# A change to a kernel

A Trainium2 kernel in Tile. Each change is traced through the code before it is run; then its result is given, and at the end why.

## The inputs

From the reference program:

~~~python
D_MODEL = 2048
BATCH = 1
SEQ = 256
DEPTH = 1
MIX_WIDTH = D_MODEL // 2
N_BRANCHES = 3
EPS = 1e-6
CHUNK = 128
GM_WIDTH = MIX_WIDTH
GM_GROUP_CH = 128
GM_GROUPS = GM_WIDTH // GM_GROUP_CH
S5_WIDTH = MIX_WIDTH
S5_GROUP_CH = 16
S5_GROUPS = S5_WIDTH // S5_GROUP_CH
S5_STATE = 64
DT_MIN = 1e-3
DT_MAX = 1e-1
SB_WIDTH = MIX_WIDTH
SB_HEAD_DIM = 128
SB_HEADS = SB_WIDTH // SB_HEAD_DIM
SB_BLOCK = 128
PROJ_COLS = 2 * GM_WIDTH + S5_WIDTH + 3 * SB_WIDTH + N_BRANCHES * D_MODEL
D_FF = 4 * D_MODEL
CHUNK_2 = 64
D_A = 768
K_A = 31
POOL_WINDOWS = (2, 4, 8, 16)
N_POOL_GROUPS = 4
POOL_GROUP = 128
D_B = N_POOL_GROUPS * POOL_GROUP
D_C = 768
K_C = 3
D_IN = 2 * D_A + D_B + 3 * D_C
N_BRANCH = 3
D_FF_2 = 4 * D_MODEL
_first_inputs = second_inputs
_narrow_inputs = second_inputs
_drawn_inputs = setup_inputs
def setup_inputs(seed=0):
    out = dict(first_inputs(seed))
    for name, value in second_inputs(seed + 1).items():
        if name != "x":
            out[name + "_2"] = value
    return out
def setup_inputs(seed=0):
    import zlib
    import numpy as np
    out = dict(_drawn_inputs(seed))
    spreads = {}
    factors = {'gm_norm_g': 3.339,
     's5_lambda_re': 64.0,
     's5_lambda_im': 30.184,
     's5_log_dt': 30.168,
     's5_b_re': 42.136,
     's5_b_im': 42.216,
     's5_c_re': 41.984,
     's5_c_im': 41.72,
     's5_b_glu': 29.852}
    for name, (base, spread) in spreads.items():
        noise = np.random.default_rng([zlib.crc32(name.encode()), seed]).standard_normal(out[name].shape)
        drawn = base * np.exp(spread * noise) if base else spread * noise
        out[name] = __import__('jax').numpy.asarray(drawn.astype(out[name].dtype))
    for name, factor in factors.items():
        out[name] = (out[name] * factor).astype(out[name].dtype)
    return out
~~~

## The kernel

This version passes the check below. Parts that the changes do not touch are left out, as marked.

~~~python
import math
from contextlib import ExitStack
import numpy as np
import concourse.bass as bass
import concourse.tile as tile
from concourse import mybir
from concourse._compat import with_exitstack
F32 = mybir.dt.float32
F32R = mybir.dt.float32r
I32 = mybir.dt.int32
AF = mybir.ActivationFunctionType
ALU = mybir.AluOpType
PSUM = bass.MemoryType.PSUM
P = 128
T = 256
D = 2048
EPS = 1e-6
WIDE = ("gg", "ao", "bo", "co", "s5", "q", "k", "v", "wo", "mi", "mo", "o2", "up", "dn")
DEBUG = True
KT = D // P
SLOTS = 8
UW = SLOTS * P
UNIT_NS = SLOTS * 325
VEC = [
    ("g1", 16), ("b_gate", 48), ("gm_g", 8), ("lre", 32), ("lim", 32), ("ldt", 32),
    ("s5_d", 8), ("b_glu", 8), ("g2", 16), ("gf", 16), ("gmix", 16), ("b_gate2", 48),
    ("b_glu2", 12), ("wdwa", 186), ("bdwa", 6), ("lng", 6), ("lnb", 6), ("pscale", 4),
    ("wdwc", 18), ("gmlp", 16), ("gfin", 16),
]
VOFF = {}
_o = 0
for _n, _w in VEC:
    VOFF[_n] = _o
    _o += _w
VECW = _o
CST = [("ident", 128), ("tri", 128), ("ones", 128), ("mask", 384), ("causal", 128), ("poolr", 64)]
COFF = {}
_o = 0
for _n, _w in CST:
    COFF[_n] = _o
    _o += _w
CSTW = _o
POOL_W = (2, 4, 8, 16)
def plan():
    units = []
    def full(arr, col, key, kt=KT, k0=0):
        s = [(arr, k0 + k, col, key) for k in range(kt)]
        for i in range(0, kt, SLOTS):
            units.append(s[i:i + SLOTS])
    for m in range(8):
        full("w_in", 16 + m, ("s5", m))
    for m in range(8):
        full("w_in", 8 + m, ("gv", m))
    for h in range(8):
        full("w_in", 24 + h, ("q", h))
        full("w_in", 32 + h, ("k", h))
        full("w_in", 40 + h, ("v", h))
    for m in range(8):
        full("w_in", m, ("gu", m))
    def gate(n, m):
        full("w_in", 48 + 16 * n + m, ("ga%d" % n, m))
    for m in range(2):
        gate(0, m)
        gate(2, m)
    for m in range(16):
        if m >= 1 and m + 1 < 16:
            gate(0, m + 1)
            gate(2, m + 1)
        full("br0", m, ("br0", m), 8)
        full("br2", m, ("br2", m), 8)
    for m in range(3):
        gate(1, m)
    for m in range(8):
        full("w_glu", m, ("glu", m), 8)
    for m in range(16):
        if m >= 3:
            gate(1, m)
        full("br1", m, ("br1", m), 8)
    for m in range(16):
        full("w_out", m, ("wo", m))
    for f in range(2):
        for m in range(32):
            full("w_mlp_in", 32 * f + m, ("mi%d" % f, m))
        for m in range(16):
            full("w_mlp_out", m, ("mo%d" % f, m), 32, 32 * f)
    for j in range(6):
        full("w_in_2", 6 + j, ("zg", j))
        full("w_in_2", j, ("zv", j))
    for j in range(6):
        full("w_in_2", 22 + j, ("gc", j))
        full("w_in_2", 28 + j, ("xv", j))
        full("w_in_2", 16 + j, ("gb", j))
    for j in range(4):
        full("w_in_2", 12 + j, ("zb", j))
    flat = []
    def more(arr, col, key, kt):
        flat.extend((arr, k, col, key) for k in range(kt))
    def gates2(m):
        more("w_gate_2", 16 + m, ("gg1", m), KT)
        more("w_gate_2", 32 + m, ("gg2", m), KT)
    gates2(0)
    for m in range(16):
        if m + 1 < 16:
            gates2(m + 1)
        more("b_out", m, ("bo", m), 4)
        more("c_out", m, ("co", m), 6)
    more("w_gate_2", 0, ("gg0", 0), KT)
    for m in range(16):
        if m + 1 < 16:
            more("w_gate_2", m + 1, ("gg0", m + 1), KT)
        more("a_out", m, ("ao", m), 6)
    units += [flat[i:i + SLOTS] for i in range(0, len(flat), SLOTS)]
    for m in range(16):
        full("w_o_2", m, ("o2", m))
    for f in range(2):
        for m in range(32):
            full("w_up_2", 32 * f + m, ("up%d" % f, m))
        for m in range(16):
            full("w_down_2", m, ("dn%d" % f, m), 32, 32 * f)
    return units
def wide(key):
    return key[0][:2] in WIDE
class Body:
    def __init__(self, ctx, tc, wts, xT, vec, cst, bcmp, bpad, cpad, gmw, gmb, wgrp, out):
        self.ctx, self.tc, self.nc = ctx, tc, tc.nc
        self.wts, self.xT, self.vecd, self.cstd = wts, xT, vec, cst
        self.bcmp, self.bpad, self.cpad, self.gmw, self.gmb, self.wgrpd, self.out = bcmp, bpad, cpad, gmw, gmb, wgrp, out
        self.units = plan()
        self.vcost, self.acost, self.vlast = 0.0, 0.0, None
        self.late = []
        self.bgs = []
        self.n = 0
        self.pending = []
        self.names = 0
    def nm(self, s):
        self.names += 1
        return "%s_%d" % (s, self.names)
    def vadd(self, out, rate, fixed, *ins):
        n = 1
        for d in out.shape[1:]:
            n *= d
        self.vcost += n * rate + fixed
        if any(not isinstance(a, float) and a.tensor.name == self.vlast for a in ins):
            self.vcost += 125
        self.vlast = out.tensor.name
    def tt(self, out, a, b, op):
        self.nc.vector.tensor_tensor(out=out, in0=a, in1=b, op=op)
        self.vadd(out, 1.04, 70, a, b)
    def mul(self, out, a, b):
        self.tt(out, a, b, ALU.mult)
    def add(self, out, a, b):
        self.tt(out, a, b, ALU.add)
    def sub(self, out, a, b):
        self.tt(out, a, b, ALU.subtract)
    def ts(self, out, a, s1, op0, s2=None, op1=None):
        if op1 is None:
            self.nc.vector.tensor_scalar(out, a, s1, None, op0=op0)
        else:
            self.nc.vector.tensor_scalar(out, a, s1, s2, op0=op0, op1=op1)
        self.vadd(out, 0.52, 130, a)
    def stt(self, out, a, s, b, op0, op1):
        self.nc.vector.scalar_tensor_tensor(out=out, in0=a, scalar=s, in1=b, op0=op0, op1=op1)
        self.vadd(out, 1.04, 130, a, b)
    def aadd(self, out, fixed):
        n = 1
        for d in out.shape[1:]:
            n *= d
        self.acost += n * 0.83 + fixed
    def act(self, out, in_, func, **kw):
        self.nc.scalar.activation(out=out, in_=in_, func=func, **kw)
        self.aadd(out, 200 + 95 * sum(not isinstance(v, float) for v in kw.values()))
    def cp(self, out, in_):
        self.nc.scalar.copy(out, in_)
        self.aadd(out, 100)
    def mm(self, out, lhsT, rhs, start=True, stop=True):
        self.nc.tensor.matmul(out, lhsT, rhs, start=start, stop=stop)
    def tp(self, out, in_):
        self.nc.tensor.transpose(out, in_, self.C("ident"))
    def V(self, name, i=0, w=1):
        o = VOFF[name] + i
        return self.vec[:, o:o + w]
    def C(self, name):
        o = COFF[name]
        return self.cst[:, o:o + dict(CST)[name]]
    def b1(self, nm="b1"):
        if nm in ("zg", "pl", "va", "lo") and self.phlb is not None:
            return self.pc.tile([P, T], F32, tag="b1b", name=self.nm(nm), bufs=10)
        return self.pb1.tile([P, T], F32, tag="b1", name=self.nm(nm), bufs=self.nb1)
    def take(self, what, n=1):
        while self.free[what] < n:
            yield 1
        self.free[what] -= n
    def give(self, what, n=1):
        self.free[what] += n
    def bps(self):
        yield from self.take("bg")
        return self.pps.tile([P, 512], F32, tag="bg", name=self.nm("bg"), bufs=4)
    def hl(self, which="hl"):
        pool, n = (self.phl, self.nhl) if which == "hl" else (self.phlb, 16)
        return pool.tile([P, 2 * T], F32R, tag=which, name=self.nm(which), bufs=n)
    def hl_parts(self, v, which="hl", scale=None):
        t = self.hl(which)
        hi, lo = t[:, 0:T], t[:, T:2 * T]
        if scale is None:
            self.cp(hi, v)
            return t, lambda: self.sub(lo, v, hi.bitcast(F32))
        self.act(hi, v, AF.Copy, scale=scale)
        return t, lambda: self.stt(lo, v, scale, hi.bitcast(F32), ALU.mult, ALU.subtract)
    def to_hl(self, v, which="hl", scale=None):
        t, low = self.hl_parts(v, which, scale)
        self.late.append(low)
        return t
    def hl_gen(self, v, which="hl", scale=None):
        t, low = self.hl_parts(v, which, scale)
        yield 1
        low()
        return t
    def spawn(self, gen, last=False):
        self.bgs.append([gen, 0, last])
        self.bgs.sort(key=lambda e: e[2])
    def run_bg(self, credit, acredit=1e9, force=False, only=None):
        v0, a0 = self.vcost, self.acost
        for e in list(self.bgs):
            if only is not None and e[2] != only:
                continue
            while force or (e[1] <= self.n and self.vcost - v0 < credit and self.acost - a0 < acredit):
                try:
                    r = next(e[0])
                except StopIteration:
                    self.bgs.remove(e)
                    break
                if r:
                    e[1] = self.n + r
                    break
        return self.vcost - v0, self.acost - a0
    def need(self, d, k):
        i = 0
        while k not in d:
            if i == 0 and DEBUG:
                print("forced", k, "at unit", self.n)
            i += 1
            assert i < 2000, k
            self.run_bg(0, force=True, only=False if i < 300 else None)
        return d[k]
    def tokens(self, *src):
        ps = yield from self.bps()
        for i, x in enumerate(src):
            for h in range(2):
                self.mm(ps[:, 2 * i + h:2 * i + h + 1], x[:, 128 * h:128 * h + 128], self.C("ones")[:, 0:1])
        return ps[:, 0:2 * len(src)]
    def warm(self, func):
        t = self.ptk.tile([P, 4], F32, tag="warm", name=self.nm("wm"), bufs=1)
        self.nc.vector.memset(t, 1.0)
        self.act(t, t, func)
    def tok(self, n=2):
        return self.ptk.tile([P, 4], F32, tag="tk", name=self.nm("tk"), bufs=12)[:, 0:n]
    def rsqrt(self, v):
        t, y = self.tok(), self.tok()
        self.act(t, v, AF.Sqrt)
        yield 0
        self.nc.vector.reciprocal(y, t)
        self.vcost += 100
        for _ in range(2):
            self.mul(t, y, y)
            self.stt(t, t, -0.5, v, ALU.mult, ALU.mult)
            self.stt(y, t, 1.5, y, ALU.add, ALU.mult)
        return y
    def spread(self, y):
        ps = yield from self.bps()
        for h in range(2):
            self.mm(ps[:, 128 * h:128 * h + 128], y[:, h:h + 1].to_broadcast([P, P]), self.C("ident"))
        return ps[:, 0:T]
    def spread_sb(self, y, nm):
        ps = yield from self.spread(y)
        yield 1
        r = self.b1(nm)
        self.cp(r, ps)
        self.give("bg")
        return r
    def rstd(self, src, n, nm="r"):
        ps = yield from self.tokens(src)
        yield 1
        v = self.tok()
        self.ts(v, ps, 1.0 / n, ALU.mult, EPS, ALU.add)
        self.give("bg")
        y = yield from self.rsqrt(v)
        yield 1
        r = yield from self.spread_sb(y, nm)
        return r
    def ss_feed(self, key, v, first, scale=None):
        kw = {} if scale is None else {"scale": scale}
        if first:
            self.SS[key] = self.b1("ss")
            self.act(self.SS[key], v, AF.Square, **kw)
        else:
            t = self.b1("sq")
            self.act(t, v, AF.Square, **kw)
            self.late.append(lambda: self.add(self.SS[key], self.SS[key], t))
    def norm_gen(self, key, n=D):
        if key != "x":
            yield 1
        self.R[key] = yield from self.rstd(self.SS[key], n)
    def load(self, n):
        if n >= len(self.units):
            return
        t = self.pw.tile([P, UW], F32, tag="raw", name=self.nm("raw"), bufs=4)
        self.nc.sync.dma_start(out=t, in_=self.wts[n])
        self.raws[n] = t
    def split_hi(self, n):
        if n >= len(self.units):
            return
        raw = self.raws[n]
        hi = self.pw.tile([P, UW], F32R, tag="hi", name=self.nm("hi"), bufs=3)
        lo = self.pw.tile([P, UW], F32R, tag="lo", name=self.nm("lo"), bufs=3)
        self.nc.scalar.copy(hi, raw)
        self.w[n] = (hi, lo)
    def split_lo(self, n):
        if n >= len(self.units):
            return
        hi, lo = self.w[n]
        self.nc.vector.tensor_tensor(out=lo, in0=self.raws.pop(n), in1=hi.bitcast(F32), op=ALU.subtract)
        self.vlast = None
    def split(self, n):
        self.split_hi(n)
        self.split_lo(n)
    def matmuls(self, n):
        hi, lo = self.w.pop(n)
        for s, (_, k, _, key) in enumerate(self.units[n]):
            if key not in self.ps:
                self.ps[key] = [self.pps.tile([P, 2 * T], F32, tag="mm", name=self.nm("mm"), bufs=4), 0]
            ps, done = self.ps[key]
            total = self.total[key]
            x = self.rhs(key, k)
            wh, wl = hi[:, s * P:(s + 1) * P], lo[:, s * P:(s + 1) * P]
            last = done == total - 1
            if wide(key):
                self.mm(ps, wh, x, start=(done == 0), stop=False)
                self.mm(ps[:, T:2 * T], wl, x[:, 0:T], start=False, stop=last)
            else:
                self.mm(ps[:, 0:T], wh, x[:, 0:T], start=(done == 0), stop=False)
                self.mm(ps[:, 0:T], wh, x[:, T:2 * T], start=False, stop=False)
                self.mm(ps[:, 0:T], wl, x[:, 0:T], start=False, stop=last)
            self.ps[key][1] = done + 1
            if done == total - 1:
                self.pending.append((key, ps))
                del self.ps[key]
    def rhs(self, key, k):
        g = key[0]
        if g in ("s5", "q", "k", "v", "gv", "gu", "ga0", "ga1", "ga2"):
            return self.h1[k]
        if g == "br0":
            return self.need(self.ya, k)
        if g == "br2":
            return self.need(self.yc, k)
        if g == "br1":
            return self.yb[k]
        if g == "glu":
            return self.need(self.g5h, k)
        if g in ("wo", "o2"):
            return self.mg[k]
        if g[:2] in ("mi", "up"):
            return self.h2[k]
        if g[:2] in ("mo", "dn"):
            return self.ff[k % 32]
        if g in ("zg", "zv", "gc", "xv", "gb", "zb", "gg0", "gg1", "gg2"):
            return self.h3[k]
        return self.need({"ao": self.za, "bo": self.zb, "co": self.zc}[g], k)
    def take_low(self, key, ps):
        if not wide(key) or key[0][:2] in ("mo", "dn", "wo", "o2"):
            return None
        t = self.b1("lo")
        self.cp(t, ps[:, T:2 * T])
        return t
    def evac(self, key, ps, low):
        g, m = key
        if low is not None:
            self.add(low, low, ps[:, 0:T])
            ps = low
        elif not wide(key):
            ps = ps[:, 0:T]
        getattr(self, "ev_" + g.rstrip("0123456789") if g not in ("s5", "o2") else "ev_" + g)(g, m, ps)
    def scale_ready(self, key):
        g = key[0]
        if g in ("s5", "q", "k", "v", "gv", "gu", "ga0", "ga1", "ga2"):
            return "x" in self.R
        if g[:2] in ("mi", "up"):
            return {"mi": "h2", "up": "h4"}[g[:2]] in self.R
        if g[0] == "z" or g[:2] in ("gc", "xv", "gb", "gg"):
            return "h3" in self.R
        return True
    def scaled(self, ps, r, nm):
        t = self.b1(nm)
        self.mul(t, ps, self.need(self.R, r))
        return t
    def add_both(self, x, ps):
        self.add(x, x, ps[:, 0:T])
        self.add(x, x, ps[:, T:2 * T])
    def ev_s5(self, g, m, ps):
        r = self.need(self.R, "x")
        self.mul(self.u5[:, m].rearrange("p (i c) -> p c i", c=64), ps.rearrange("p (c i) -> p c i", i=4),
                 r.rearrange("p (c i) -> p c i", i=4))
        self.s5_ready = m + 1
    def ev_q(self, g, m, ps):
        self.qkv[g, m] = self.scaled(ps, "x", "q")
    ev_k = ev_q
    def ev_v(self, g, m, ps):
        self.ev_q(g, m, ps)
        self.spawn(self.attention(m))
    def ev_gv(self, g, m, ps):
        t = self.gv[m] = self.scaled(ps, "x", "gv")
        self.act(t, t, AF.Gelu_apprx_tanh)
        self.ss_feed("gm", t, m == 0)
        if m == 7:
            self.spawn(self.gmlp())
    def ev_gu(self, g, m, ps):
        t = self.scaled(ps, "x", "gu")
        self.act(t, t, AF.Gelu_apprx_tanh)
        self.gu[m] = t
    def ev_ga(self, g, m, ps):
        t = self.scaled(ps, "x", "sg")
        self.act(t, t, AF.Sigmoid, bias=self.V("b_gate", 16 * int(g[2]) + m))
        self.sg[g[2], m] = t
    def ev_br(self, g, m, ps):
        t = self.sg.pop((g[2], m))
        self.mul(t, t, ps)
        if g == "br0":
            self.pm[m] = t
        elif g == "br2":
            self.add(self.pm[m], self.pm[m], t)
            if m == 15:
                self.br_done = True
        else:
            if m == 0:
                self.phase2()
            p = self.pm.pop(m)
            self.add(t, t, p)
            self.mg[m] = self.to_hl(t, "hlb")
    def ev_glu(self, g, m, ps):
        t = self.b1("glu")
        self.act(t, ps, AF.Sigmoid, bias=self.V("b_glu", m))
        y = self.b1("yb")
        self.mul(y.rearrange("p (c i) -> p i c", i=4), t.rearrange("p (i c) -> p i c", c=64),
                 self.u5[:, m].rearrange("p (i c) -> p i c", c=64))
        self.yb[m] = self.to_hl(y)
    def prefetch_x(self, m):
        if m % 4:
            return
        t = self.pc.tile([P, 4, T], F32, tag="x1", name=self.nm("x1"), bufs=4)
        self.nc.gpsimd.dma_start(out=t, in_=self.xT[:, m:m + 4, :])
        for j in range(4):
            self.x1[m + j] = t[:, j]
        self.x1g[m // 4] = t
    def ev_wo(self, g, m, ps):
        x = self.x1[m]
        self.add_both(x, ps)
        self.h2[m] = self.to_hl(x, "hl", self.V("g2", m))
        self.ss_feed("h2", x, m == 0)
        if m == 15:
            self.spawn(self.norm_gen("h2"))
    def ff_feed(self, r, m, ps):
        t = self.b1("ff")
        self.stt(t, ps, 0.0, self.need(self.R, r), ALU.max, ALU.mult)
        self.act(t, t, AF.Square)
        self.ff[m] = self.to_hl(t, "hl" if m < 16 else "hlb")
    def ev_mi(self, g, m, ps):
        self.ff_feed("h2", m, ps)
    def ev_mo(self, g, m, ps):
        x = self.x1[m]
        self.add_both(x, ps)
        if g == "mo1":
            self.h3[m] = self.to_hl(x, "hl", self.gfm[:, m:m + 1])
            self.ss_feed("n1", x, m == 0)
            self.ss_feed("n2", x, m == 0, self.V("gf", m))
            if m == 15:
                self.spawn(self.norm_mid())
    def norm_mid(self):
        yield 1
        ps = yield from self.tokens(self.SS["n1"], self.SS["n2"])
        yield 1
        va, vb = self.tok(), self.tok()
        self.ts(va, ps[:, 0:2], 1.0 / D, ALU.mult, EPS, ALU.add)
        self.ts(vb, va, EPS, ALU.mult)
        self.stt(vb, ps[:, 2:4], 1.0 / D, vb, ALU.mult, ALU.add)
        self.give("bg")
        rb = yield from self.rsqrt(vb)
        yield 1
        self.R["h3"] = yield from self.spread_sb(rb, "rb")
        ra = yield from self.rsqrt(va)
        yield 1
        ra = yield from self.spread_sb(ra, "ra")
        for m in range(16):
            x = self.x1[m]
            self.stt(x, x, self.V("gf", m), ra, ALU.mult, ALU.mult)
            yield 0
        self.y_ready[0] = True
    def ev_zg(self, g, m, ps):
        t = self.scaled(ps, "h3", "zg")
        self.act(t, t, AF.Sigmoid, bias=self.V("b_glu2", 6 + m))
        self.sg["z", m] = t
    def ev_zv(self, g, m, ps):
        t = self.scaled(ps, "h3", "zv")
        u = self.pad("ua", 30)
        self.stt(u[:, 30:30 + T], t, self.V("b_glu2", m), self.sg.pop(("z", m)), ALU.add, ALU.mult)
        self.spawn(self.conv_a(m, u), True)
    def pad(self, nm, w):
        t = self.pc.tile([P, 30 + T], F32, tag="pad", name=self.nm(nm), bufs=8)
        self.nc.gpsimd.memset(t[:, 0:w], 0.0)
        return t
    def conv_a(self, j, u):
        a = self.b1("va")
        self.ts(a, u[:, 0:T], self.V("wdwa", 31 * j), ALU.mult, self.V("bdwa", j), ALU.add)
        yield 0
        for k in range(1, 31):
            self.stt(a, u[:, k:k + T], self.V("wdwa", 31 * j + k), a, ALU.mult, ALU.add)
            yield 0
        self.va[j] = a
        if len(self.va) == 6:
            self.spawn(self.lnorm())
    def lnorm(self):
        s = self.b1("s")
        self.add(s, self.va[0], self.va[1])
        for j in range(2, 6):
            self.add(s, s, self.va[j])
            yield 0
        yield 2
        ps = yield from self.tokens(s)
        yield 1
        mu = self.tok()
        self.ts(mu, ps, 1.0 / 768, ALU.mult)
        self.give("bg")
        yield 1
        mu = yield from self.spread_sb(mu, "mu")
        yield 1
        for j in range(6):
            self.sub(self.va[j], self.va[j], mu)
            yield 0
        for j in range(6):
            t = self.b1("sq")
            self.act(t, self.va[j], AF.Square)
            yield 1
            if j:
                self.add(s, s, t)
            else:
                s = t
        yield 2
        r = yield from self.rstd(s, 768)
        yield 1
        for j in range(6):
            self.mul(self.va[j], self.va[j], r)
            yield 0
            if j % 2:
                self.spawn(self.silu(j - 1))
                self.spawn(self.silu(j))
    def silu(self, j):
        yield 1
        v, t, y = self.va[j], self.b1("t"), self.b1("y")
        self.act(t, v, AF.Sigmoid, scale=self.V("lng", j), bias=self.V("lnb", j))
        self.ts(y, v, self.V("lng", j), ALU.mult, self.V("lnb", j), ALU.add)
        yield 1
        self.mul(y, y, t)
        yield 1
        self.za[j] = yield from self.hl_gen(y)
    def ev_gc(self, g, m, ps):
        self.sg[g, m] = self.scaled(ps, "h3", "gc")
    def ev_xv(self, g, m, ps):
        t = self.scaled(ps, "h3", "xv")
        u = self.pad("uc", 2)
        self.mul(u[:, 2:2 + T], t, self.sg.pop(("gc", m)))
        self.sg["uc", m] = u
    def ev_gb(self, g, m, ps):
        t = self.scaled(ps, "h3", "gb")
        self.spawn(self.conv_c(m, self.sg.pop(("uc", m)), t))
    def conv_c(self, j, u, gb):
        a = self.b1("vc")
        self.ts(a, u[:, 0:T], self.V("wdwc", 3 * j), ALU.mult)
        for k in (1, 2):
            self.stt(a, u[:, k:k + T], self.V("wdwc", 3 * j + k), a, ALU.mult, ALU.add)
        yield 0
        self.mul(a, a, gb)
        self.zc[j] = yield from self.hl_gen(a)
    def ev_zb(self, g, m, ps):
        u = self.pad("ub", 16)
        self.mul(u[:, 16:16 + T], ps, self.need(self.R, "h3"))
        self.spawn(self.pool_b(m, u))
    def pool_b(self, j, u):
        w = POOL_W[j]
        cur, step = u, 1
        while step < w:
            nxt = self.pc.tile([P, 30 + T], F32, tag="pad", name=self.nm("pl"), bufs=8)
            lo = 2 * step - 1
            self.add(nxt[:, lo:16 + T], cur[:, lo:16 + T], cur[:, lo - step:16 + T - step])
            cur, step = nxt, 2 * step
            yield 0
        s = cur[:, 16:16 + T]
        self.mul(s[:, 0:16], s[:, 0:16], self.C("poolr")[:, 16 * j:16 * j + 16])
        t = self.b1("pl")
        self.stt(t, s, 1.0 / w, u[:, 16:16 + T], ALU.mult, ALU.subtract)
        yield 2
        ps = (yield from self.bps())[:, 0:T]
        self.mm(ps, self.wgrp[:, j, :], t)
        yield 1
        self.zb[j] = yield from self.hl_gen(ps, "hl", self.V("pscale", j))
        self.give("bg")
    def ev_gg(self, g, m, ps):
        t = self.scaled(ps, "h3", "gg")
        self.act(t, t, AF.Sigmoid, bias=self.V("b_gate2", 16 * int(g[2]) + m))
        self.sg[g[2], m] = t
    def ev_bo(self, g, m, ps):
        t = self.sg.pop(("1", m))
        self.mul(t, t, ps)
        self.pm[m] = t
    def ev_co(self, g, m, ps):
        t = self.sg.pop(("2", m))
        self.mul(t, t, ps)
        self.add(self.pm[m], self.pm[m], t)
    def ev_ao(self, g, m, ps):
        t = self.sg.pop(("0", m))
        self.mul(t, t, ps)
        self.add(t, t, self.pm.pop(m))
        self.mg[m] = self.to_hl(t, "hlb")
    def ev_o2(self, g, m, ps):
        self.need(self.y_ready, 0)
        x = self.x1[m]
        self.add_both(x, ps)
        self.h2[m] = self.to_hl(x, "hl", self.V("gmlp", m))
        self.ss_feed("h4", x, m == 0)
        if m == 15:
            self.spawn(self.norm_gen("h4"))
    def ev_up(self, g, m, ps):
        self.ff_feed("h4", m, ps)
    def ev_dn(self, g, m, ps):
        x = self.x1[m]
        self.add_both(x, ps)
        if g == "dn1":
            self.ss_feed("fin", x, m == 0)
            if m == 0:
                self.warm(AF.Sqrt)
            self.act(x, x, AF.Copy, scale=self.V("gfin", m))
            if m == 15:
                self.spawn(self.final())
    def final(self):
        ps = yield from self.tokens(self.SS["fin"])
        v = self.tok()
        self.ts(v, ps, 1.0 / D, ALU.mult, EPS, ALU.add)
        y = yield from self.rsqrt(v)
        ps = yield from self.spread(y)
        r = self.b1("r")
        self.cp(r, ps)
        sent = 0
        for m in range(16):
            x = self.x1[m]
            if m % 3 == 2:
                self.nc.gpsimd.tensor_tensor(out=x, in0=x, in1=r, op=ALU.mult)
            else:
                self.mul(x, x, ps)
            if m in (0, 1, 3, 7, 11, 15):
                q = self.nc.scalar if m in (1, 7, 15) else self.nc.sync
                q.dma_start(out=self.out[:, sent:m + 1, :], in_=self.x1g[m // 4][:, sent % 4:m % 4 + 1, :])
                sent = m + 1
    def attention(self, h):
        q, k, v = (self.qkv.pop((g, h)) for g in "qkv")
        yield from self.take("at", 3)
        zp = yield from self.bps()
# ... lines 664 to 669 left out
        def at(nm):
            return self.pa.tile([P, 384], F32, tag="at", name=self.nm(nm), bufs=6)
# ... lines 672 to 706 left out
    def gmlp(self):
        while not self.us_done:
            yield 1
        wb = self.pa.tile([P, 2, 8, 128], F32, tag="gu", name="gmw", bufs=1)
# ... lines 711 to 723 left out
    def gm_pair(self, i, w, b):
# ... lines 725 to 731 left out
        vs = self.pa.tile([P, 512], F32, tag="wt", name=self.nm("gms"), bufs=2)
# ... lines 733 to 740 left out
        ts = []
# ... lines 742 to 770 left out
    def s5_tables(self):
        st = self.pa.tile([P, 10, 32], F32, tag="st", name="st", bufs=1)
        sti = self.pa.tile([P, 32], I32, tag="sti", name="sti", bufs=1)
        self.AR = self.pa.tile([P, 11, 32], F32, tag="AR", name="AR", bufs=1)
        self.AI = self.pa.tile([P, 11, 2, 32], F32, tag="AI", name="AI", bufs=1)
        self.K = self.pa.tile([P, 2, 32], F32, tag="K", name="K", bufs=1)
# ... lines 777 to 806 left out
        AR, AI = self.AR, self.AI
# ... lines 808 to 813 left out
        are, aim = AR[:, 0, :], AI[:, 0, 1, :]
# ... lines 815 to 844 left out
    def s5(self):
        yield from self.s5_tables()
        AR, AI, u5 = self.AR, self.AI, self.u5
        kb = [self.pa.tile([P, 3, P], F32, tag="kb", name=self.nm("kb"), bufs=2) for _ in range(2)]
        for t in kb:
            self.nc.gpsimd.memset(t, 0.0)
        def T(i):
            return self.pa.tile([P, 512], F32, tag="T%d" % i, name=self.nm("T"), bufs=1)
        E, US = None, None
# ... lines 854 to 866 left out
        for half in range(2):
            ts = slice(16 * half, 16 * half + 16)
            AB = self.pa.tile([P, 2, 16, 4, 16], F32, tag="AB", name=self.nm("AB"), bufs=1)
            Bc = self.pa.tile([P, 2, 16, 16], F32, tag="Cq", name=self.nm("Bc"), bufs=1)
# ... lines 871 to 882 left out
            if half == 0:
# ... lines 884 to 886 left out
                US = self.pa.tile([P, 16, 2, 64], F32, tag="gu", name="US", bufs=1)
# ... lines 888 to 895 left out
                E = self.pa.tile([P, 2, 32, 65], F32, tag="S", name="E", bufs=1)
# ... lines 897 to 899 left out
            for j in range(5):
# ... lines 901 to 910 left out
                if j < 4:
                    yield from self.take("wt")
                    W = self.pa.tile([P, 512], F32, tag="wt", name=self.nm("wt"), bufs=2)
# ... lines 914 to 925 left out
        V = E[:, :, :, 1:65].rearrange("p r t (b j) -> p r t b j", j=8)
# ... lines 927 to 947 left out
        for qd in range(4):
            sl = slice(8 * qd, 8 * qd + 8)
            C = self.pa.tile([P, 2, 8, 32], F32, tag="Cq", name=self.nm("Cq"), bufs=1)
            B = self.pa.tile([P, 2, 8, 32], F32, tag="Bq", name=self.nm("Bq"), bufs=1)
            self.nc.gpsimd.dma_start(out=C, in_=self.cpad[:, qd])
            self.nc.gpsimd.dma_start(out=B, in_=self.bpad[:, qd])
            CA = self.pa.tile([P, 4, 2, 8, 32], F32, tag="AB", name=self.nm("CA"), bufs=1)
# ... lines 955 to 990 left out
            for bl in range(2):
# ... lines 992 to 1000 left out
                for ri in range(2):
                    for i in range(3):
                        for q in range(4):
                            self.mm(ps[pp[q], 64 * i:64 * i + 64], CA[:, i + 1, ri, 4 * bl + q, :],
                                    E[:, ri, 4 * m + q, 0:64], False, ri == 1 and i == 2)
                yield 1
                self.stt(u5[:, m], u5[:, m], self.V("s5_d", m), ps, ALU.mult, ALU.add)
# ... lines 1008 to 1013 left out
        lows = []
        for m in range(8):
            t, low = self.hl_parts(u5[:, m])
            lows.append((m, t, low))
        yield 1
        for m, t, low in lows:
            low()
            self.g5h[m] = t
            yield 0
    def phase2(self):
        while self.bgs:
            self.run_bg(0, force=True)
        self.ctx_a.close()
        self.phlb = self.ctx.enter_context(self.tc.tile_pool(name="hlb", bufs=1))
        self.pc = self.ctx.enter_context(self.tc.tile_pool(name="pc", bufs=1))
        self.wgrp = self.pc.tile([P, 4, 128], F32, tag="wgrp", name="wgrp", bufs=1)
        self.nc.gpsimd.dma_start(out=self.wgrp, in_=self.wgrpd)
        self.gfm = self.pc.tile([P, 16], F32, tag="gfm", name="gfm", bufs=1)
        self.mul(self.gfm, self.V("gf", 0, 16), self.V("gmix", 0, 16))
    def start(self):
        nc = self.nc
        xs = self.pa.tile([P, 16, T], F32, tag="S", name="xs", bufs=1)
        nc.scalar.dma_start(out=self.vec[:, 0:16], in_=self.vecd[:, 0:16])
        self.warm(AF.Sqrt)
        for i in range(4):
            nc.sync.dma_start(out=xs[:, 4 * i:4 * i + 4, :], in_=self.xT[:, 4 * i:4 * i + 4, :])
            if i in (0, 2):
                self.load(i // 2)
        for i in range(2, 4):
            self.load(i)
        nc.sync.dma_start(out=self.vec[:, 16:], in_=self.vecd[:, 16:])
        nc.sync.dma_start(out=self.cst, in_=self.cstd)
        self.h1 = {}
        ss = [self.pa.tile([P, 4, T], F32, tag=g, name=self.nm("sq"), bufs=1) for g in ("gu", "AB")]
        ss += [self.u5[:, 0:4], self.u5[:, 4:8]]
        def feed(i):
            for k in range(4 * i, 4 * i + 4):
                self.h1[k], low = self.hl_parts(xs[:, k, :], "hl", self.V("g1", k))
                low()
        def square(i):
            self.act(ss[i], xs[:, 4 * i:4 * i + 4, :], AF.Square)
        feed(0)
        self.split(0)
        feed(1)
        feed(2)
        self.split(1)
        feed(3)
        def gen():
            for i in range(4):
                square(i)
            yield 1
            self.add(ss[0], ss[0], ss[1])
            self.add(ss[2], ss[2], ss[3])
            s = ss[0]
            self.add(s, s, ss[2])
            self.add(s[:, 0:2], s[:, 0:2], s[:, 2:4])
            self.SS["x"] = self.b1("ss")
            self.add(self.SS["x"], s[:, 0, :], s[:, 1, :])
            yield 2
            yield from self.norm_gen("x")
            self.spawn(self.s5(), True)
        self.spawn(gen())
    def run(self):
        ctx, tc, nc = self.ctx, self.tc, self.nc
        self.nb1, self.nhl = 27, 32
        cp = ctx.enter_context(tc.tile_pool(name="const", bufs=1))
        self.pw = ctx.enter_context(tc.tile_pool(name="w", bufs=1))
        self.pb1 = ctx.enter_context(tc.tile_pool(name="b1", bufs=1))
        self.phl = ctx.enter_context(tc.tile_pool(name="hl", bufs=1))
        self.ptk = ctx.enter_context(tc.tile_pool(name="tk", bufs=1))
        self.pps = ctx.enter_context(tc.tile_pool(name="ps", bufs=1, space=PSUM))
        self.ctx_a = ExitStack()
        self.phlb = None
        self.pa = self.ctx_a.enter_context(tc.tile_pool(name="pa", bufs=1))
        self.u5 = self.pa.tile([P, 8, T], F32, tag="u5", name="u5", bufs=1)
        self.vec = cp.tile([P, VECW], F32, name="vec")
        self.cst = cp.tile([P, CSTW], F32, name="cst")
        self.raws, self.w, self.ps = {}, {}, {}
        self.R, self.SS = {}, {}
        self.free = {"bg": 4, "at": 6, "wt": 2}
        self.total = {}
        for u in self.units:
            for s in u:
                self.total[s[3]] = self.total.get(s[3], 0) + 1
        for d in ("qkv", "gv", "gu", "sg", "pm", "ya", "yb", "yc", "g5h", "mg", "x1", "x1g", "h2",
                  "h3", "ff", "va", "za", "zb", "zc", "y_ready"):
            setattr(self, d, {})
        self.s5_ready = 0
        self.us_done = False
        self.br_done = False
        N = len(self.units)
        first = {}
        for i, u in enumerate(self.units):
            first.setdefault(u[0][3], i)
        with tc.manual_schedule():
            self.start()
            self.load(4)
            self.load(5)
            credit = acredit = 0.0
            for n in range(N):
                self.n = n
                self.load(n + 6)
                v0, a0 = self.vcost, self.acost
                ready = []
                while self.pending and (self.scale_ready(self.pending[0][0]) or len(self.pending) >= 3):
                    key, ps = self.pending.pop(0)
                    ready.append((key, ps, self.take_low(key, ps)))
                self.split_hi(n + 2)
                for e in ready:
                    self.evac(*e)
                self.split_lo(n + 2)
                late, self.late = self.late, []
                for f in late:
                    f()
                if n + 4 < N:
                    k = self.units[n + 4][0][3]
                    if k[0] == "wo" and first[k] == n + 4:
                        self.prefetch_x(k[1])
                self.matmuls(n)
                credit = min(credit + UNIT_NS - 1135 - (self.vcost - v0), 3000.0)
                acredit = min(acredit + UNIT_NS - 950 - (self.acost - a0), 3000.0)
                if credit > 0 and acredit > 0:
                    v, a = self.run_bg(credit, acredit)
                    credit, acredit = credit - v, acredit - a
            self.n = N
            for key, ps in self.pending:
                self.evac(key, ps, self.take_low(key, ps))
            for f in self.late:
                f()
            while self.bgs:
                self.n += 1
                self.run_bg(1e9)
@with_exitstack
def tile_kernel(ctx, tc, *aps):
    Body(ctx, tc, *aps).run()
def _pcol(a):
    return np.asarray(a).reshape(-1, P).T
def _layout(i):
    f = np.float32
    g = lambda n: np.asarray(i[n])
    W = {
        "w_in": g("w_in")[0], "br0": g("w_branch")[0, 0], "br1": g("w_branch")[0, 1], "br2": g("w_branch")[0, 2],
        "w_glu": g("s5_w_glu")[0], "w_out": g("w_out")[0], "w_mlp_in": g("w_mlp_in")[0],
        "w_mlp_out": g("w_mlp_out")[0], "w_in_2": g("w_in_2")[0], "w_gate_2": g("w_gate_2")[0],
# ... lines 1158 to 1160 left out
    units = plan()
    wts = np.empty((len(units), P, UW), f)
    for n, u in enumerate(units):
        for s, (a, k, m, _) in enumerate(u):
            wts[n, :, s * P:(s + 1) * P] = W[a][k * P:(k + 1) * P, m * P:(m + 1) * P]
    xT = np.ascontiguousarray(g("x")[0].reshape(T, KT, P).transpose(2, 1, 0))
    def states(a):
        return a.reshape(32, 2, 64).transpose(1, 2, 0).reshape(P, 32)
    ldt = np.repeat(g("s5_log_dt")[0][:, None], 64, axis=1)
    cols = {
        "g1": _pcol(g("norm1_g")), "b_gate": _pcol(g("b_gate")), "gm_g": _pcol(g("gm_norm_g")),
# ... lines 1172 to 1175 left out
        "wdwa": g("w_dw_a_2")[0].reshape(31, 6, P).transpose(2, 1, 0).reshape(P, 186),
        "bdwa": _pcol(g("b_dw_a_2")), "lng": _pcol(g("ln_g_a_2")), "lnb": _pcol(g("ln_b_a_2")),
        "pscale": _pcol(g("pool_scale_2")),
        "wdwc": g("w_dw_c_2")[0].reshape(3, 6, P).transpose(2, 1, 0).reshape(P, 18),
        "gmlp": _pcol(g("g_mlp_2")), "gfin": _pcol(g("g_final_2")),
    }
    vec = np.concatenate([cols[n] for n, _ in VEC], axis=1)
    s = np.arange(P)
    upper = (s[:, None] < s[None, :]).astype(f)
    poolr = np.ones((4, 16), f)
    for j, w in enumerate(POOL_W):
        poolr[j] = w / np.minimum(np.arange(1, 17), w).astype(f)
    cc = {
        "ident": np.eye(P, dtype=f), "tri": upper.T, "ones": np.ones((P, P), f),
        "mask": np.concatenate([upper, np.ones((P, P), f), upper], axis=1),
        "causal": (s[:, None] <= s[None, :]).astype(f),
        "poolr": np.broadcast_to(poolr.reshape(1, 64), (P, 64)),
    }
    cst = np.concatenate([cc[n] for n, _ in CST], axis=1)
    def pad(w):
        o = np.zeros((2, 64, 4, 2, 8, 2, 16), f)
        for gg in range(2):
            o[gg, :, :, :, :, gg] = w[gg]
        return o.reshape(P, 4, 2, 8, 32)
    bs = np.stack([g("s5_b_re")[0], g("s5_b_im")[0]]).reshape(2, 32, 2, 64, 16).transpose(2, 3, 0, 1, 4)
    cs = np.stack([g("s5_c_re")[0], g("s5_c_im")[0]]).reshape(2, 32, 2, 16, 64).transpose(2, 4, 0, 1, 3)
    quarters = lambda w: w.reshape(2, 64, 2, 4, 8, 16).transpose(0, 1, 3, 2, 4, 5)
    bcmp = bs.reshape(P, 2, 2, 16, 16).transpose(0, 2, 1, 3, 4)
    bpad, cpad = pad(quarters(bs)), pad(quarters(cs))
    return [
        ("wts", wts), ("xT", xT), ("vec", vec), ("cst", cst), ("bcmp", bcmp), ("bpad", bpad), ("cpad", cpad),
        ("gmw", g("gm_w_s")[0].transpose(2, 0, 1)), ("gmb", g("gm_b_s")[0]),
        ("wgrp", g("w_pool_grp_2")[0].transpose(1, 0, 2)),
    ]
def kernel(**inputs):
# ... lines 1211 to 1214 left out
    for name, a in _layout(inputs):
        a = np.ascontiguousarray(a)
        arrays["in_" + name] = a
        args.append(nc.dram_tensor("in_" + name, a.shape, mybir.dt.from_np(a.dtype), kind="ExternalInput").ap())
    args.append(nc.dram_tensor("out_0", (P, KT, T), F32, kind="ExternalOutput").ap())
# ... lines 1220 to 1225 left out
~~~

## The check

Each version is built for the chip and then run in the instruction-level simulator with its race detector on. The run must end, and the outputs must be finite and agree with the reference within bounds. A version can fail by a data race, a semaphore race, a deadlock, NaN or inf, wrong values, a read of memory that it has not written, or a refusal by the build. The simulator fills memory that was never written with NaN and refuses most reads of bytes that still belong to an earlier tile. Tile gives a tile its slot at its first write; tiles of one tag take their slots in the order in which the code first writes them, while other ready work may be reordered; a deadlock over slots is found when the kernel is built.

## Change 1, to the kernel above

~~~diff
--- before.py
+++ after.py
@@ -15,7 +15,7 @@
 T = 256
 D = 2048
 EPS = 1e-6
-WIDE = ("gg", "ao", "bo", "co", "s5", "q", "k", "v", "wo", "mi", "mo", "o2", "up", "dn")
+WIDE = ("zg","zv","zb","gc","xv", "gg", "ao", "bo", "co", "s5", "q", "k", "v", "wo", "mi", "mo", "o2", "up", "dn")
 DEBUG = True
 KT = D // P
 SLOTS = 8
@@ -47,8 +47,10 @@
         s = [(arr, k0 + k, col, key) for k in range(kt)]
         for i in range(0, kt, SLOTS):
             units.append(s[i:i + SLOTS])
-    for m in range(8):
-        full("w_in", 16 + m, ("s5", m))
+    for b in range(0, 8, 4):
+        for k0 in (0, 8):
+            for m in range(b, b + 4):
+                full("w_in", 16 + m, ("s5", m), 8, k0)
     for m in range(8):
         full("w_in", 8 + m, ("gv", m))
     for h in range(8):
@@ -1035,15 +1037,14 @@
         xs = self.pa.tile([P, 16, T], F32, tag="S", name="xs", bufs=1)
         nc.scalar.dma_start(out=self.vec[:, 0:16], in_=self.vecd[:, 0:16])
         self.warm(AF.Sqrt)
-        for i in range(4):
-            nc.sync.dma_start(out=xs[:, 4 * i:4 * i + 4, :], in_=self.xT[:, 4 * i:4 * i + 4, :])
-            if i in (0, 2):
-                self.load(i // 2)
-        for i in range(2, 4):
-            self.load(i)
-        nc.sync.dma_start(out=self.vec[:, 16:], in_=self.vecd[:, 16:])
-        nc.sync.dma_start(out=self.cst, in_=self.cstd)
         self.h1 = {}
+        for what in ("x", 0, "x", 1, "x", 2, "x", 3):
+            if what == "x":
+                i = len(self.h1)
+                nc.sync.dma_start(out=xs[:, 4 * i:4 * i + 4, :], in_=self.xT[:, 4 * i:4 * i + 4, :])
+                self.h1[i] = None
+            else:
+                self.load(what)
         ss = [self.pa.tile([P, 4, T], F32, tag=g, name=self.nm("sq"), bufs=1) for g in ("gu", "AB")]
         ss += [self.u5[:, 0:4], self.u5[:, 4:8]]
         def feed(i):
@@ -1055,24 +1056,27 @@
         feed(0)
         self.split(0)
         feed(1)
-        feed(2)
         self.split(1)
-        feed(3)
-        def gen():
-            for i in range(4):
-                square(i)
-            yield 1
+        def early():
+            feed(3)
+            square(0)
+            square(1)
+        def middle():
+            square(2)
+            square(3)
             self.add(ss[0], ss[0], ss[1])
             self.add(ss[2], ss[2], ss[3])
+        def total():
             s = ss[0]
             self.add(s, s, ss[2])
             self.add(s[:, 0:2], s[:, 0:2], s[:, 2:4])
             self.SS["x"] = self.b1("ss")
             self.add(self.SS["x"], s[:, 0, :], s[:, 1, :])
-            yield 2
+            self.spawn(gen())
+        def gen():
             yield from self.norm_gen("x")
             self.spawn(self.s5(), True)
-        self.spawn(gen())
+        self.hooks = {0: lambda: feed(2), 1: early, 2: middle, 3: total}
     def run(self):
         ctx, tc, nc = self.ctx, self.tc, self.nc
         self.nb1, self.nhl = 27, 32
@@ -1108,6 +1112,8 @@
         with tc.manual_schedule():
             self.start()
             self.load(4)
+            nc.sync.dma_start(out=self.cst, in_=self.cstd)
+            nc.sync.dma_start(out=self.vec[:, 16:], in_=self.vecd[:, 16:])
             self.load(5)
             credit = acredit = 0.0
             for n in range(N):
@@ -1129,6 +1135,8 @@
                     k = self.units[n + 4][0][3]
                     if k[0] == "wo" and first[k] == n + 4:
                         self.prefetch_x(k[1])
+                if n in self.hooks:
+                    self.hooks.pop(n)()
                 self.matmuls(n)
                 credit = min(credit + UNIT_NS - 1135 - (self.vcost - v0), 3000.0)
                 acredit = min(acredit + UNIT_NS - 950 - (self.acost - a0), 3000.0)
~~~

### Trace

**Step 1. The hunks.**
1. `WIDE` gains `zg, zv, zb, gc, xv`. This touches PSUM tag `mm`, `take_low` and tag `b1b`.
2. `plan()` reorders the 16 `s5` units into two blocks of four columns, low k half then high half. This touches tag `mm`, `self.ps` and `wts`.
3. `start` interleaves the x and weight DMAs on sync. The `cst` and `vec[:, 16:]` DMAs leave it.
4. `feed(2)`, `feed(3)`, the squares and the sums move into `self.hooks`. This touches `xs`, `ss`, `u5` and `hl`.
5. `run` issues the `cst` and `vec[:, 16:]` DMAs between `load(4)` and `load(5)`.
6. `run` pops hook n before `matmuls(n)`.

**Step 2. Wide arithmetic.** `self.mm(ps, wh, x, start=(done == 0), stop=False)` writes 512 fp32 columns, which is 2 KiB or one bank. `wl` times `x[:, 0:T]` then adds into columns 256–511. The three products are those of the narrow path, and `evac` restores them with `self.add(low, low, ps[:, 0:T])`. That add has one PSUM input and one SBUF input, within the Trainium skill's PSUM page's limit of one PSUM tensor input per VectorE instruction. The start flag covers the whole bank on the first matmul. Each key has its own bank, so no other group's bits are cleared.

The prefix test `key[0][:2]` also has to be checked. `gb`, `gv`, `gu` and `ga0` do not match the new names. The `ev_*` handlers receive `low` as a [P, 256] tile, the shape they had before. The values agree.

**Step 3. Can the four open `s5` groups run out of `mm` slots?** There are four `mm` slots, plus four of `bg`, giving eight banks. Units 0–3 open keys 0–3 with k = 0..7. Units 4–7 add k = 8..15 and finish one key each; `total` is 16 for each key.
- At n=5 and n=6 the pending list is [0], then [0,1].
- At n=7 it is [0,1,2]. If `"x"` is not in `R`, `len(self.pending) >= 3` pops key 0, and `need(self.R, "x")` forces the generator.
- At n=8 `R["x"]` exists, so 1, 2 and 3 are popped and evacuated before `matmuls(8)` first writes the tile of key 4.

The second block ends at unit 15, and key 7 is evacuated at n=16 before the second tile of the `gv` keys is needed. Every new `mm` tile is preceded in code by the release of an older one.

**Step 4. Is `h1[k]` always a real tile?** The DMA loop stores `self.h1[i] = None` for i = 0..3 so that `len` counts 0, 1, 2, 3. `feed(0)` overwrites entries 0..3 and `feed(1)` writes 4..7, both inside `start`. Hook 0 writes 8..11 and hook 1 writes 12..15. Units 0–3 use only k ≤ 7, and unit 4 is the first to use k ≥ 8. No placeholder is read.

**Step 5. Sync queue.** The order is x0, 0, x1, 1, x2, 2, x3, 3, load 4, `cst`, `vec`, load 5, load 6. Tag `raw` has four slots, so load 4 waits for `split(0)` and load 5 for `split(1)`. Could either split depend on something queued behind it? On ScalarE the order is `feed(0)`, split 0, `feed(1)`, split 1. These need x0, x1, raw 0, raw 1 and `V("g1", k)`, which lies in `vec[:, 0:16]` loaded from the scalar queue. Load 6 waits for split 2, which needs raw 2, queued earlier. No cycle forms.

The first use of `cst` is `tokens`, inside `gen()`, spawned at hook 3. The first printed use of later `vec` columns also follows both DMAs in code, so Tile has the writer on record. `nc` is bound in `run`. The internals of `s5_tables` are left out, but it runs only after `gen`.

**Step 6. Hooks and the buffers they borrow.** Hook 1 writes ss[0] (tag `gu`) and ss[1] (tag `AB`). Hook 2 writes ss[2] and ss[3], which are `u5[:, 0:4]` and `u5[:, 4:8]`, then adds both pairs. Hook 3 reads ss[0] and ss[2] and writes `SS["x"]`. `ev_s5` first overwrites `u5` no earlier than n=5, after these reads in code, so Tile orders the overwrite. `xs` (tag `S`) is last read at hook 2. `E`, `US` and `AB` belong to `s5()`, which is spawned only after `R["x"]` is set. All four quarters are summed exactly once: 0+1, 2+3, then together, then 4→2→1 slices.

**Step 7. Does the generator start before `SS["x"]` exists?** `self.spawn(gen())` is the last line of `total`. Before n=3 `bgs` is empty and no evacuation occurs, so nothing calls `need`. ScalarE credit is negative after the hooks (about -1658 at n=3), so `gen` begins near n=5. Step 3's forced path covers the lateness. `need` with `only=False` does reach it, because it was spawned with `last` False.

**Step 8. Tag `hi`/`lo`, three slots.** Split 3 at n=1 takes the slot released by `matmuls(0)`, earlier in code. Hook feeds come after the split and before the matmuls, and `matmuls(0)` needs neither. This closes.

**Step 9. Tag `b1b`, ten slots, now also holding `lo` of five more groups.** At the first `zg` keys, while `h3` is late, at most three `lo` and two `zg` tiles live, with no `va`. At j=5 there are at most five `va`, one `zg` and one or two `lo`, so eight. In the `gc`/`xv` phase there are up to six `va` plus a few `lo`. In the `zb` phase, at most six `va`, one or two `pl`, and one or two `lo` give ten at the extreme. `run_bg` exhausts its credit on the first `conv_a`, so fewer than six `va` are normally started there. The count stays within ten, though this is the closest place.

**Step 10. Tag `pad`, eight slots, since extra VectorE cost slows `conv_a`.** Each wide key adds about 460 ns of booked cost. By the end of `zg`/`zv` about one convolution is done, leaving about five `ua`; one or two `uc` bring it to seven. By `zb` roughly three `ua` remain, beside `u`, `cur` and `nxt` of one `pool_b` and perhaps the next `ub`: seven. Pool and `conv_c` generators sort ahead of `conv_a`. The estimate fits, but it rests on booked costs, not an exact bound; some of `pool_b`'s surroundings are marked partly left out.

**Step 11. Weighing.** No certain fault was found. The riskiest new access is the first write of `lo` and `pad` tiles under the changed pace. It is closed by the sequential run of `conv_a` in `run_bg` and by `add(low, low, ps[:, 0:T])` followed at once by the handler that frees `low`. The four-bank `s5` block is closed by the evacuation at n=8. The forecast is a pass, with a slot deadlock as the remaining doubt.

Verdict before the run: it passes the check (chance of passing: 86 in 100).

### Result

The version deadlocked.

~~~text
DeadlockException: Deadlock detected!
Tile y_3394_21159 (needed by I-21161, InstTensorScalarPtr from kernel.py::161) is waiting for a slot of tag 'b1' of pool 'b1' (bufs=27); all of that tag's slots are held by gg_2962_18780, gg_2985_18901, gg_3014_19070, gg_3039_19213, gg_3064_19356, gg_3089_19499, gg_3118_19668, gg_3143_19811, gg_3169_19955, gg_3193_20097, gg_3222_20266, gg_3247_20409, gg_3273_20551, gg_3301_20695, gg_3336_20875, gg_3366_21029, gg_3377_21090, rb_2619_16802, t_3385_21142, t_3387_21146, t_3389_21150, t_3391_21154, t_3393_21158, y_3386_21143, y_3388_21147, y_3390_21151, y_3392_21155.
Tile raw_3395_21162 (needed by I-21163, InstDMACopy from kernel.py::309) is waiting for a slot of tag 'raw' of pool 'w' (bufs=4); all of that tag's slots are held by raw_3362_21021, raw_3368_21051, raw_3372_21080, raw_3380_21114.
If the tiles on a line above must be live at the same time, raise bufs= for their tag or give some of them another tag.
  line 1228, in kernel: with tile.TileContext(nc) as tc:
~~~

## Trying a fix

The first line concerns tag `b1`: 17 `gg`, one `rb`, five `t` and four `y` hold 27 slots, and the fifth `y` needs another. The `raw` line is the stalled pipeline behind it. Five `silu` generators each ran `v, t, y` in one `run_bg`; each `t` and `y` is freed only by later instructions. By then sixteen gate tiles for `bo` and `gg2` of column 15 were live, with `R["h3"]`: 18 + 10 = 28. The wider `WIDE` set this off: more booked VectorE cost delays `conv_a`, hence `lnorm` and `silu`, into the full gate phase. Step 9 counted only `b1b`. A repair must bound `silu` at any pace. Its `y` is avoidable: `va[j]` has no later reader and can be overwritten in place.

~~~diff
--- before.py
+++ after.py
@@ -556,11 +556,11 @@
     def silu(self, j):
         yield 1
-        v, t, y = self.va[j], self.b1("t"), self.b1("y")
+        v, t = self.va[j], self.b1("t")
         self.act(t, v, AF.Sigmoid, scale=self.V("lng", j), bias=self.V("lnb", j))
-        self.ts(y, v, self.V("lng", j), ALU.mult, self.V("lnb", j), ALU.add)
-        yield 1
-        self.mul(y, y, t)
-        yield 1
-        self.za[j] = yield from self.hl_gen(y)
+        self.ts(v, v, self.V("lng", j), ALU.mult, self.V("lnb", j), ALU.add)
+        yield 1
+        self.mul(v, v, t)
+        yield 1
+        self.za[j] = yield from self.hl_gen(v)
     def ev_gc(self, g, m, ps):
         self.sg[g, m] = self.scaled(ps, "h3", "gc")
~~~

Six `silu` generators now add at most six `t`, so even 18 gate tiles and `rb` make 25 of 27. The sigmoid reads `v` before `ts` overwrites it, an order that Tile keeps, and the arithmetic is unchanged. The six `va` stay longer in `b1b`; with two or three `lo` they make at most nine of ten. The `hl` total stays 16 + 4 + 6 + 6 = 32. A later fault hidden by this one is the remaining doubt. Chance of passing: 88 in 100.

The patched version passed the check.

The run confirms that the slot deadlock is gone and that the overwrite of `va[j]` keeps the values; the patched version was not run on a chip. The patch cures the fault for the check: `silu` asks for one `b1` tile instead of two, and the five new `WIDE` names stay. It gives up the early release of each `va`, which now holds its `b1b` slot through `hl_gen`. The four changed lines were tested only together.

## Why change 1 failed

The rule: a first write waits for a free slot of its tag, and under `tc.manual_schedule()`, where each engine issues its instructions in the order written, a wait that only instructions behind it can end is refused when the kernel is built. In `silu` the `yield 1` before `self.mul(y, y, t)` lets several generators open before any releases. Before the change they likely ran while fewer gate tiles were held; that timing is not printed.

On a chip. The build stops while the instructions are being ordered, so no program exists and nothing reaches a chip.

The trace in hindsight. Step 9 counted only `b1b` and called it "the closest place"; no step counted `b1`. Step 10 saw that "extra VectorE cost slows `conv_a`", but followed the delay only to `pad`, not on to `lnorm` and `silu`.

Leaving `b1` uncounted takes for granted that a tag receiving no new tiles keeps its peak. The printed code shows otherwise: `self.pm[m] = t` in `ev_bo` keeps one gate tile per m until `ev_ao`, so the same `silu` tiles cost more room the later they are opened.

Step 11 left "a slot deadlock as the remaining doubt", but tied the risk to `lo` and `pad`, which the message does not name. Step 10 also said that some of `pool_b`'s surroundings are "marked partly left out", which is false: `ev_zb`, `pad`, `pool_b` and the convolutions are printed whole.

To carry over. When a change adds booked cost in a kernel whose background work is paced by credit, recount every slot tag that the delayed generators use at their later time, including tags that gain no tile. Count the tiles of all generators that can be open together, whether one pass or several passes opened them.
